# Sequence block with S5, GLA, attention, cross-attention and feed-forward in split fp32r

A Trainium2 kernel in Tile, and a series of changes to it. Each change is traced through the code, then its result is given.

The kernel normalises eight 128-token tiles, runs three gated branches (S5, GLA and dilated attention), merges them, and then adds cross-attention and a feed-forward stage. Each operand of `gemm` is split into a high and a low fp32r part, and `gemm` accumulates three products per K step in one PSUM bank. `Stream` loads weights through three `raw` slots on the SP queue and splits them into two-slot `whi` and `wlo` tiles, with the copy on the Scalar engine and the subtraction by default on the Vector engine. Generators in `Sides` and the `spend` clock place side work between the K steps. The framework's semaphores on tile accesses order the engines, and the slot counts of each tag bound how far loads run ahead.

## The inputs

The reference program's inputs, by name, type and shape:

~~~text
x: float32 [1, 1024, 1024]
mem: float32 [1, 256, 1024]
g_mix: float32 [1, 1024]
w_in: float32 [1, 1024, 9744]
s5_a_re: float32 [1, 32, 64]
s5_a_im: float32 [1, 32, 64]
s5_log_step: float32 [1, 32]
s5_b_re: float32 [1, 32, 64, 16]
s5_b_im: float32 [1, 32, 64, 16]
s5_c_re: float32 [1, 32, 16, 64]
s5_c_im: float32 [1, 32, 16, 64]
s5_d: float32 [1, 512]
w_glu: float32 [1, 512, 512]
b_glu: float32 [1, 512]
w_gla_gate: float32 [1, 16, 256]
b_gla_gate: float32 [1, 256]
g_gla_out: float32 [1, 128]
w_branch: float32 [1, 3, 512, 1024]
w_out: float32 [1, 1024, 1024]
g_mem: float32 [1024]
g_cross: float32 [1, 1024]
w_xq: float32 [1, 1024, 1024]
w_xkv: float32 [1, 1024, 2048]
w_xo: float32 [1, 1024, 1024]
g_mlp: float32 [1, 1024]
w_up: float32 [1, 1024, 4096]
w_down: float32 [1, 4096, 1024]
g_final: float32 [1024]
~~~

## The kernel

This version passes the check below. Parts that the changes do not touch are left out, as marked.

~~~python
import math
from contextlib import ExitStack
import numpy as np
import concourse.bass as bass
import concourse.tile as tile
from concourse import mybir
F32 = mybir.dt.float32
F32R = mybir.dt.float32r
U8 = mybir.dt.uint8
AF = mybir.ActivationFunctionType
ALU = mybir.AluOpType
AX = mybir.AxisListType
PSUM = bass.MemoryType.PSUM
DRAM = bass.MemoryType.DRAM
P = 128
D = 1024
SEQ = 1024
NT = SEQ // P
KD = D // P
FF = 4096
MEM = 256
EPS = 1e-6
C_U, C_GQ, C_GK, C_GV, C_LR, C_AQ, C_AK, C_AV, C_GT = 0, 512, 768, 1024, 1536, 2064, 3600, 5136, 6672
LEVELS = (64, 32, 16, 8, 4, 2, 1)
DIL = (1, 4, 8)
L5 = 8
NCH = SEQ // L5
MW = 5
QS_POOL = 0
PR_ACT = 0
NI = 6
N_WARM = 14
GV_AT = 1
DEF2 = 4
OUT = (NT, P, KD, P)
NWAIT = 2
NSUB = 2
S5_SAVED = {"GTr": [4, 128], "GTi": [4, 128], "CLr": [576], "CLi": [576], "Tz": [8, 128], "ctab": [516], "stab": [516]}
MAGIC = 12582912.0
PI2 = (6.28125, 0.0019350051879882812, 2 * math.pi - 6.28125 - 0.0019350051879882812)
PI_IN = float(np.nextafter(np.float32(math.pi), np.float32(0)))
RATE = {"s5prep": 0.5, "s5a": 0.9, "gprep": 0.7, "gla": 1.0, "s5b": 1.0, "att": 0.8, "merge": 0.7, "tail": 1.8, "loadx": 0.1, "cross": 2.0, "cross2": 2.0, "norm1": 0.8, "norm2": 1.8, "yb": 0.8}
GLA_PRE = (0, 2, 4, 6, 8)
GLA_L0 = 4
GLA_SP = 2
GLA_LV = (0, 2, 4, 6)
GLA_OUT = (0, 2, 4, 5, 7, 9)
GLA_O1 = 4
GLA_PER = 16
GATES_EARLY = [(1, j) for j in range(4)] + [(0, j) for j in range(4)] + [(2, 0)]
MARKS = []
class Sides:
    def __init__(self):
        self.live = []
    def add(self, gen, rate):
        s = [gen, rate, 0.0]
        self.live.append(s)
        return s
    def tick(self, w=1.0):
        for s in list(self.live):
            s[2] += s[1] * w
            while s[2] >= 1.0 and s in self.live:
                s[2] -= 1.0
                self._step(s)
    def _step(self, s):
        try:
            next(s[0])
        except StopIteration:
            self.live.remove(s)
    def finish(self, s):
        while s in self.live:
            self._step(s)
def body(tc, I, out, dbg=None, stop=None):
    nc = tc.nc
    PE, V, S, G, SP = nc.tensor, nc.vector, nc.scalar, nc.gpsimd, nc.sync
    es = ExitStack()
    uid = [0]
    def T(pool, shape, tag, dt=F32, bufs=None):
        uid[0] += 1
        return pool.tile(shape, dt, tag=tag, name=f"{tag}_{uid[0]}", bufs=bufs)
    def tap(name, ap):
        if dbg is not None and name in dbg:
            SP.dma_start(dbg[name], ap)
    def pool(name, **kw):
        return tc.tile_pool(name=name, bufs=1, **kw)
    def open_pool(name, **kw):
        cm = pool(name, **kw)
        p = cm.__enter__()
        return p, lambda: cm.__exit__(None, None, None)
# ... lines 90 to 93 left out
    pm = es.enter_context(tc.tile_pool(name="pm", bufs=3, space=PSUM))
    pq = es.enter_context(tc.tile_pool(name="pq", bufs=5, space=PSUM))
    dr = es.enter_context(tc.tile_pool(name="dr", bufs=1, space=DRAM))
    es.enter_context(tc.manual_schedule())
    def mtile(shape):
        return T(pm, shape, "m")
    def qtile(shape):
        return T(pq, shape, "q")
    def tt(eng, o, a, b, op):
        return eng.tensor_tensor(out=o, in0=a, in1=b, op=op)
    def mul(o, a, b, eng=None):
        return tt(eng or V, o, a, b, ALU.mult)
    def add(o, a, b, eng=None):
        return tt(eng or V, o, a, b, ALU.add)
    def sub(o, a, b, eng=None):
        return tt(eng or V, o, a, b, ALU.subtract)
    def ts(o, a, s1, op0, s2=None, op1=None, eng=None):
        kw = {} if op1 is None else dict(op1=op1)
        return (eng or V).tensor_scalar(out=o, in0=a, scalar1=s1, scalar2=s2, op0=op0, **kw)
    def stt(o, a, s, b, op0, op1):
        return V.scalar_tensor_tensor(out=o, in0=a, scalar=s, in1=b, op0=op0, op1=op1)
    def act(o, a, f, **kw):
        return S.activation(o, a, f, **kw)
    def f(ap):
        return ap.bitcast(F32)
    def split(hi, lo, src, eng=None):
        S.copy(hi, src)
        sub(lo, src, f(hi), eng=eng)
    last = [""]
    def mark(nm):
        if dbg is not None:
            MARKS.append((nm, last[0]))
    def mm(o, l, r, start=True, stop=True):
        i = PE.matmul(o, l, r, start=start, stop=stop)
        last[0] = i.ins.name if hasattr(i, 'ins') else getattr(i, 'name', '')
    npool, close_n = open_pool("n0", side="right")
    xs = []
    def p0_x(t, q):
        x = T(npool, [P, KD, P], "x", bufs=4)
        q.dma_start(x, I["x"][t])
        xs.append(x)
    p0_x(0, SP)
    gv = T(cst, [P, 5, KD], "gv")
    G.dma_start(gv, I["c_g"])
    ident = T(cst, [P, P], "ident")
    S.dma_start(ident, I["c_ident"])
    lmask = T(cst, [P, 7 * 64], "lmask", U8)
    mhalf = T(cst, [P, 8], "mhalf")
    V.memset(mhalf, -0.5)
    act(T(cst, [P, 8], "warm"), mhalf, AF.Sigmoid)
    ones = T(cst, [P, P], "ones")
    V.memset(ones, 1.0)
    hsum = T(cst, [P, 2], "hsum")
    V.memset(hsum, 0.0)
    V.memset(hsum[0:64, 0:1], 1.0)
    V.memset(hsum[64:128, 1:2], 1.0)
    def tr(o, a):
        n = a.shape[0]
        PE.transpose(o, a, ident[:n, :n])
    A_hi = T(slot, [P, KD * SEQ], "A_hi", F32R)
    A_lo = T(slot, [P, KD * SEQ], "A_lo", F32R)
    H = [a.rearrange("p (k n) -> p k n", k=KD) for a in (A_hi, A_lo)]
    H2 = [a.rearrange("p (h k n) -> p h k n", h=2, k=KD) for a in (A_hi, A_lo)]
    sides = Sides()
    state = {}
    blocks = []
    def plan(src):
        blocks.append(src if isinstance(src, list) else [src])
    def kp(ap):
        return ap.rearrange("(k p) c -> p k c", p=P)
    w_in = I["w_in"]
    def win(c0, n=256):
        plan(kp(w_in[:, c0:c0 + n]))
    for j in range(2):
        win(C_LR + 264 * j, 264)
    for c in (C_U, C_U + 256, C_GQ, C_GK):
        win(c)
    for i, (n, j) in enumerate(GATES_EARLY):
        if i == GV_AT:
            win(C_GV)
# ... lines 174 to 188 left out
    for j in range(2):
        plan(kp(I["w_branch"][2, :, 512 * j:512 * (j + 1)]))
    for nm, nb in (("w_out", 4), ("w_xkv", 8), ("w_xq", 4), ("w_xo", 4)):
        for j in range(nb):
            plan(kp(I[nm][:, 256 * j:256 * (j + 1)]))
    NB = FF // 256
    for j in range(NB + 1):
# ... lines 196 to 199 left out
    HB = 1056
    class Stream:
        def __init__(self):
            self.i = 0
            self.n_load = 0
            self.raw = []
            self.hl = {}
            self.todo = []
            for x in range(3):
                if x == 2:
                    p0_x(1, SP)
                self.load()
            p0_x(2, SP)
            self.begin(0)
        def load(self):
            i, half = divmod(self.n_load, 2)
            self.n_load += 1
            if i >= len(blocks):
                return
            src = blocks[i]
            k, c = src[0].shape[1], sum(x.shape[2] for x in src)
            r = T(wp, [P, HB], "raw", bufs=3)
            v = r[:, :k // 2 * c].rearrange("p (k c) -> p k c", k=k // 2)
            a = 0
            for x in src:
                SP.dma_start(v[:, :, a:a + x.shape[2]], x[:, half * (k // 2):(half + 1) * (k // 2), :])
                a += x.shape[2]
            self.raw.append(r)
        def begin(self, i):
            if i >= len(blocks):
                return
            src = blocks[i]
            k, c = src[0].shape[1], sum(x.shape[2] for x in src)
            hi = T(wp, [P, 2 * HB], "whi", F32R, bufs=2)
            lo = T(wp, [P, 2 * HB], "wlo", F32R, bufs=2)
            self.hl[i] = (hi, lo, k, c)
            n = k * c
            for q in range(4):
                self.todo.append((hi[:, q * n // 4:(q + 1) * n // 4], lo[:, q * n // 4:(q + 1) * n // 4], q, n // 4))
        def tick(self, eng=None):
            if self.todo:
                hi, lo, q, n = self.todo.pop(0)
                a = (q % 2) * n
                split(hi, lo, self.raw[0][:, a:a + n], eng)
                if q % 2:
                    self.raw.pop(0)
                    self.load()
        def next(self, ahead=True):
            i = self.i
            self.i += 1
            while self.todo:
                self.tick()
            if ahead:
                self.begin(i + 1)
            hi, lo, k, c = self.hl.pop(i)
            return [x[:, :k * c].rearrange("p (k c) -> p k c", k=k) for x in (hi, lo)]
    ws = Stream()
    clock = [0.0, 0]
    TICK = 1280.0
    late = []
    def defer(fn, n=1):
        late.append((clock[1] + n, fn))
    def flush():
        while late:
            late.pop(0)[1]()
    def spend(ns):
        clock[0] += ns
        while clock[0] >= TICK:
            clock[0] -= TICK
            clock[1] += 1
            while late and late[0][0] <= clock[1]:
                late.pop(0)[1]()
            if clock[1] % 2 == 0:
                ws.tick()
            sides.tick()
    def gemm(ps, lhs, rhs, K):
        for k in range(K):
            lh, ll = lhs(k)
            rh, rl = rhs(k)
            n = 1
            for d in rh.shape[1:]:
                n *= d
            ns = max(107.0, n / 2.4)
            mm(ps, lh, rh, start=(k == 0), stop=False)
            mm(ps, lh, rl, start=False, stop=False)
            mm(ps, ll, rh, start=False, stop=(k == K - 1))
            if k < K - 1:
                spend(3 * ns)
        clock[0] += 3 * ns
    def both(fn):
        return lambda k: (fn(0, k), fn(1, k))
    def rstd(r, ss, n, width):
        ts(r, ss, 1.0 / n, ALU.mult, EPS, ALU.add, eng=G)
        tt(G, r, r, mhalf[:, :width], ALU.pow)
    def root_a(ss):
        n = ss[0].shape[1] // P
        ps = qtile([P, 4])
        for t in range(n):
            for i, a in enumerate(ss):
                mm(ps[:, t:t + 1], a[:, t * P:(t + 1) * P], ones[:, 0:1], start=(i == 0), stop=(i == len(ss) - 1))
        r = T(ev, [P, 4], "rs4", bufs=3)[:, :n]
        ts(r, ps[:, :n], EPS, ALU.add)
        tt(G, r, r, mhalf[:, :n], ALU.pow)
        return r
    def root_b(r, dg):
        n = r.shape[1]
        dg = dg.rearrange("p (t n) -> p t n", n=P)
        mul(dg, ident.unsqueeze(1).to_broadcast([P, n, P]), r.unsqueeze(2).to_broadcast([P, n, P]))
        ps = qtile([P, n * P])
        mm(ps, ones, dg.rearrange("p t n -> p (t n)"))
        return ps
    def tile_sq(p, x, g, n=1):
        sq = T(p, [P, KD, P], "sq", bufs=n)
        act(sq, x, AF.Square, scale=1.0 / 32)
        red = T(p, [P, P], "red", bufs=2)
        V.tensor_reduce(out=red, in_=sq.rearrange("p k n -> p n k"), op=ALU.add, axis=AX.X)
        mul(x, x, g.unsqueeze(2).to_broadcast([P, KD, P]), eng=G)
        return red
    def tile_scale(x, rs):
        for q in range(2):
            c = x[:, 4 * q:4 * q + 4, :]
            mul(c, c, rs.unsqueeze(1).to_broadcast([P, 4, P]))
    def tile_split(dst, x, t):
        for q in range(2):
            k = slice(4 * q, 4 * q + 4)
            split(dst[0][:, k, t * P:(t + 1) * P], dst[1][:, k, t * P:(t + 1) * P], x[:, k, :])
    gin, close_gin = open_pool("gin")
    gob = T(gin, [P, P], "gob")
    lm32 = T(npool, [P, 7 * 64], "lm32")
    wg = T(gin, [16, 256], "wg")
    bg = T(gin, [P, 2], "bg")
    hs = {}
    def p0_a(t):
        hs[t] = tile_sq(npool, xs[t], gv[:, 0], 2)
    def p0_m(t):
        hs[t] = root_a([hs[t]])
    def p0_r(t):
        hs[t] = root_b(hs[t], T(npool, [P, P], "rs", bufs=2))
    def p0_s(t):
        tile_scale(xs[t], hs.pop(t))
    def p0_b(t):
        tile_split(H, xs[t], t)
    RG_d = T(dr, [P, NT, 512], "RG_d")
    U_d = T(dr, [P, 32, L5, 16], "U_d")
    GT_d = T(dr, [3, KD, P, SEQ], "GT_d")
    YB_d = [T(dr, [P, 4, SEQ], f"YB_d{x}", F32R) for x in range(2)]
    M1_d = T(dr, [KD, P, SEQ], "M1_d")
    s5_d = {n: [T(dr, [P] + w, f"{n}_d{q}") for q in range(4)] for n, w in S5_SAVED.items()}
    LR = T(gin, [P, NT, 16], "LR")
    def r_evac(j, t, ps):
        c0, n = (16, 248) if j == 0 else (0, 264)
        d0 = 0 if j == 0 else 248
        if j == 0:
            S.copy(LR[:, t, :], ps[:, 0:16])
        sg = T(ev, [P, 512], "e1", bufs=2)[:, :n]
        act(sg, ps[:, c0:c0 + n], AF.Sigmoid)
        rg = T(ev, [P, 512], "e2", bufs=2)[:, :n]
        mul(rg, ps[:, c0:c0 + n], sg)
        a = 0
        while a < n:
            b = min(n, a + P - (d0 + a) % P)
            o = (d0 + a) % P
            mul(rg[:, a:b], rg[:, a:b], gob[:, o:o + b - a], eng=G)
            a = b
        SP.dma_start(RG_d[:, t, d0:d0 + n], rg)
    rho = T(cst, [P, 16], "rho")
    def s5a(p, prm):
        N = 16
        def t_(n=N):
            return T(p, [P, n], f"s5t{uid[0]}")
        are, aim, lst, dD, i32, Br, Bi, Cr, Ci = prm
        yield
        D0 = T(p, [32, N, 16], "D0")
        mul(D0, dD.unsqueeze(2).to_broadcast([32, N, 16]), i32.unsqueeze(1).to_broadcast([32, N, 16]))
        step, er, th = t_(), t_(), t_()
        act(step, lst, AF.Exp)
# ... lines 376 to 384 left out
        n_, a_, b_ = t_(), t_(), t_()
        ts(n_, th, 1.0 / (2 * math.pi), ALU.mult, MAGIC, ALU.add)
        ts(n_, n_, MAGIC, ALU.subtract)
        stt(a_, n_, -PI2[0], th, ALU.mult, ALU.add)
        stt(a_, n_, -PI2[1], a_, ALU.mult, ALU.add)
        stt(a_, n_, -PI2[2], a_, ALU.mult, ALU.add)
        ts(a_, a_, PI_IN, ALU.min, -PI_IN, ALU.max)
        sn, cs = t_(), t_()
# ... lines 393 to 462 left out
        for qd in range(4):
# ... lines 464 to 467 left out
            def lamB(o, a, b, eng):
                mul(o, a[:, js, 7::-1].unsqueeze(3).to_broadcast(w4),
                    b[:, js, :].unsqueeze(2).to_broadcast(w4), eng=eng)
# ... lines 471 to 491 left out
            def lamC(o, a, b, eng):
                mul(o, a[:, js, :].unsqueeze(3).to_broadcast(w9),
                    b[:, js, :].unsqueeze(2).to_broadcast(w9), eng=eng)
# ... lines 495 to 497 left out
            yield
            sub(CLr, CLr, ct)
            ct = T(p, [P, 4, 9, 16], "ct", bufs=2)
            lamC(CLi, PWr, Ci, V)
            lamC(ct, PWi, Cr, G)
            yield
            fl = lambda a: a.rearrange("p a b c -> p (a b c)")
            stt(fl(CLi), fl(CLi), -1.0, fl(ct), ALU.mult, ALU.subtract)
            G.dma_start(s5_d["CLr"][qd], fl(CLr))
            G.dma_start(s5_d["CLi"][qd], fl(CLi))
            yield
            ps = qtile([32, 4, P])
            for j in range(4):
                mm(ps[:, j, :], Bdr[:, j0 + j, :], CLr[:, j, 0:8, :].rearrange("p t c -> p (t c)"), stop=False)
                mm(ps[:, j, :], Bdi[:, j0 + j, :], CLi[:, j, 0:8, :].rearrange("p t c -> p (t c)"), start=False)
            yield
            add(Kpad[:, :, 112:128], ps[:, :, 0:16], D0[:, js, :])
            S.copy(Kpad[:, :, 128:240], ps[:, :, 16:128])
            for s in range(L5):
                for x in range(2):
                    SP.dma_start(s5_d["Tz"][qd][s * 16:(s + 1) * 16, x::2, :],
                                 Kpad[x * 16:(x + 1) * 16, :, (7 - s) * 16:(7 - s) * 16 + 128])
            yield
# ... lines 521 to 524 left out
            V.tensor_copy(ctab[:, :, 1], rc[:, js])
            V.tensor_copy(stab[:, :, 1], rs[:, js])
            n = 1
            while n < NCH:
                d, a = slice(n + 1, 2 * n + 1), slice(1, n + 1)
                wb = [P, 4, n]
                bc, bs = (x[:, :, n:n + 1].to_broadcast(wb) for x in (ctab, stab))
                mul(ctab[:, :, d], ctab[:, :, a], bc)
                mul(x1[:, :, :n], stab[:, :, a], bs)
                sub(ctab[:, :, d], ctab[:, :, d], x1[:, :, :n])
                mul(stab[:, :, d], ctab[:, :, a], bs)
                mul(x1[:, :, :n], stab[:, :, a], bc)
                add(stab[:, :, d], stab[:, :, d], x1[:, :, :n])
                n *= 2
                if n in (8, 32, 64):
                    yield
            G.dma_start(s5_d["ctab"][qd], ctab.rearrange("p a b -> p (a b)"))
            G.dma_start(s5_d["stab"][qd], stab.rearrange("p a b -> p (a b)"))
            yield
    prm = T(gin, [P, 4 * D], "GV")
    s5prm = [prm[:, 16 * i:16 * (i + 1)] for i in range(3)] + [prm[0:32, 16 * i:16 * (i + 1)] for i in (3, 4)] \
        + [prm[:, 256 * i:256 * (i + 1)].rearrange("p (a b) -> p a b", a=16) for i in range(1, 5)]
    def late_loads():
        G.dma_start(gob, I["g_gla_out"].partition_broadcast(P))
        yield
        G.dma_start(lm32, I["c_lmask"])
        G.dma_start(wg, I["w_gla_gate"])
        G.dma_start(bg, I["b_gla_gate"])
        yield
        G.dma_start(s5prm[0], I["s5_a_re"])
        G.dma_start(s5prm[1], I["s5_a_im"])
        yield
        for x in range(2):
            G.dma_start(s5prm[2][x * 64:(x + 1) * 64, :], I["s5_log_step"][x].partition_broadcast(64))
        yield
        G.dma_start(s5prm[3], I["s5_d"])
        G.dma_start(s5prm[4], I["c_id16"])
        yield
        for i, nm in enumerate(("s5_b_re", "s5_b_im", "s5_c_re", "s5_c_im")):
            G.dma_start(s5prm[5 + i], I[nm])
            yield
    lload = late_loads()
    wps = mtile([P, 512])
    for i in range(N_WARM):
        mm(wps[:, :P], ones, ones)
    def p1_gemm(t, j):
        w = w01[j]
        ps = mtile([P, 264])
        gemm(ps, both(lambda x, k: H[x][:, k, t * P:(t + 1) * P]), both(lambda x, k: w[x][:, k, :]), KD)
        r_evac(j, t, ps)
    p0_a(0)
    ws.tick()
    p0_m(0)
    ws.tick()
    p0_r(0)
    p0_s(0)
    p0_x(3, SP)
    p0_b(0)
    ws.tick()
    ws.tick()
    p0_a(1)
    w01 = [ws.next()]
    ws.tick()
    ws.tick()
    next(lload)
    gemms = []
    for t in range(NT):
        gemms += [(t, j) for j in range(2 if t < NI else 1)]
    plan1 = {}
    def at(i, fn, t):
        plan1.setdefault(max(i, 0), []).append((fn, t))
    for t in range(1, NT):
        c = min(gemms.index((t, 0)), 2 * NI) - (t > 2)
        if t > 1:
            at(c - 4, p0_a, t)
        at(c - 2, p0_m, t)
        at(c - 1, p0_r, t)
        at(c - 1, p0_s, t)
        at(c - 1, p0_b, t)
        if t + 3 < NT:
            at(c, lambda x: p0_x(x, SP), t + 3)
    for i, (t, j) in enumerate(gemms):
        for fn, x in plan1.get(i, []):
            fn(x)
        if i == 1:
            w01.append(ws.next(ahead=False))
        p1_gemm(t, j)
        if j == 0:
            next(lload, None)
    ws.begin(2)
    for _ in lload:
        pass
    V.tensor_copy(lmask, lm32)
    close_n()
    s5ap, close_s5a = open_pool("s5a", side="right")
    sd_s5a = sides.add(s5a(s5ap, s5prm), RATE["s5prep"])
    for t in range(NI, NT):
        for _ in range(4 // (NT - NI)):
            ws.tick()
        p1_gemm(t, 1)
    tap("hT_hi", f(A_hi))
    def fm(w, evac, rhs, nf=2, nh=2, K=KD, width=512, mid=None):
        for h in range(nh):
            for fi in range(nf):
                if h == 1 and fi == 0 and mid is not None:
                    mid()
                ps = mtile([P, width])
                gemm(ps, both(lambda x, k: w[x][:, k, fi * P:(fi + 1) * P]), both(lambda x, k: rhs(x, k, h)), K)
                evac(fi, h, ps)
    def fmH(w, evac):
        fm(w, evac, lambda x, k, h: H[x][:, k, h * 512:(h + 1) * 512])
    def tm(w, evac, lhs, n=256, K=KD, nt=NT, pre=None):
        for t in range(nt):
            if pre is not None:
                pre(t)
            ps = mtile([P, n])
            gemm(ps, both(lambda x, k: lhs(x, k, t)), both(lambda x, k: w[x][:, k, :]), K)
            evac(t, ps)
    alt = [0]
    def cp(o, a):
        alt[0] ^= 1
        if alt[0]:
            S.copy(o, a)
        else:
            V.tensor_copy(o, a)
    def s5b(p, GH):
        got = [{} for _ in range(5)]
        def load(qd, names):
            if qd > 3:
                return
            for n in names:
                two = n in ("Ut", "ctab", "stab")
                t = got[qd][n] = T(p, [P, 8, P] if n == "Ut" else [P] + S5_SAVED[n], n, bufs=2 if two else 1)
                G.dma_start(t, U_d[:, 8 * qd:8 * qd + 8].rearrange("p g s c -> p g (s c)") if n == "Ut" else s5_d[n][qd])
        load(0, ("Ut", "GTr", "GTi", "ctab", "stab"))
        yield
# ... lines 661 to 663 left out
        for qd in range(4):
# ... lines 665 to 668 left out
            for q in range(2):
                ps = qtile([P, 4, P])
                for k in range(4):
                    g_ = 4 * q + k
# ... lines 673 to 675 left out
            SS = []
# ... lines 677 to 718 left out
            CL = [cur[n].rearrange("p (a b) -> p a b", a=4) for n in ("CLr", "CLi")]
# ... lines 720 to 740 left out
    def gla_prep(p, B):
        LRT = [T(ev, [16, 512], "e1", bufs=2) for q in range(2)]
# ... lines 743 to 782 left out
    def gla(p, B, GQ, GK, GV):
# ... lines 784 to 787 left out
        def tpair(tp, base):
            sl = slice(tp * 256, (tp + 1) * 256)
            b, q_, k_ = B[:, :, sl], GQ[:, :, sl], GK[:, :, sl]
            s = {}
            def at(tick, fn):
                ev_list.append((base + tick, len(ev_list), fn))
            def e0():
# ... lines 795 to 801 left out
            def e1():
                mul(s["Qe"], s["Qe"], q_)
                act(s["Ke"], s["Ke"], AF.Exp, scale=1.0 / 16)
            def e2():
                Ke = s["Ke"]
                mul(Ke[:, 1, :], Ke[:, 1, :], k_[:, 1, :], eng=G)
                mul(Ke[:, 0, :], Ke[:, 0, :], k_[:, 0, :])
# ... lines 809 to 817 left out
            def e4():
                s["KeT"] = T(p, [P, 4, P], "KeT", bufs=2)
                S.copy(s["KeT"], s["pst"])
                s["ST"] = T(p, [P, 8, P], "ST", bufs=2)
                mul(s["ST"], s["dg"].rearrange("p a x -> p (a x)").unsqueeze(2).to_broadcast([P, 8, P]),
                    ident.unsqueeze(1).to_broadcast([P, 8, P]))
            for i, fn in enumerate((e0, e1, e2, e3, e4)):
                at(GLA_PRE[i], fn)
            def level(li, Hh, l0):
# ... lines 827 to 829 left out
                def ea():
                    E = r["E"] = T(p, [P, 2, 256], "E", bufs=2)
                    ev_ = r["ev"] = E.rearrange("p h (b x n) -> p h b x n", x=2, n=Hh)
                    ref = bv[:, :, :, 0, Hh - 1:Hh].to_broadcast([P, 2, nb, Hh])
                    sub(ev_[:, :, :, 1, :], bv[:, :, :, 1, :], ref, eng=G)
                    sub(ev_[:, :, :, 0, :], ref, bv[:, :, :, 0, :])
                    act(E, E, AF.Exp, scale=1.0 / 16)
                def eb():
                    E = r["E"]
# ... lines 839 to 846 left out
                def ec():
                    ps = r["pl"] = qtile([P, 8, 64])
                    for t in range(2):
                        for hp in range(2):
                            a = t * 2 + hp
                            mm(ps[:, 2 * a:2 * a + 2, :], r["Kt"][:, hp, t * P:(t + 1) * P],
                               r["Qt"][:, hp, :, t * 64:(t + 1) * 64])
                def ed():
                    n1 = 64 // Hh
                    V.copy_predicated(
                        s["ST"].rearrange("p h (b x n) -> p h b x n", x=2, n=Hh)[:, :, :, 1, :],
                        lmask[:, li * 64:(li + 1) * 64].rearrange("p (b n) -> p b n", n=Hh).unsqueeze(1).to_broadcast([P, 8, n1, Hh]),
                        r["pl"].rearrange("p h (b n) -> p h b n", n=Hh))
# ... lines 860 to 890 left out
                def oc():
                    o1 = r["o1"] = T(ev, [P, 4, P], "e2", bufs=2)
                    mul(o1, r["po"], r["st"][:, 4:8].unsqueeze(2).to_broadcast([P, 4, P]))
                def od():
                    o2 = r["o1"].rearrange("p h d -> p (h d)")
                    mul(o2, o2, r["rg"], eng=G)
                def oe():
                    pt = r["pt"] = qtile([P, 4, P])
                    for h in range(4):
                        tr(pt[:, h, :], r["o1"][:, h, :])
                def of():
                    hi = T(p, [P, 4, P], "sp_hi", F32R)
                    lo = T(p, [P, 4, P], "sp_lo", F32R)
                    split(hi, lo, r["pt"])
                    for x, y in enumerate((hi, lo)):
                        G.dma_start(YB_d[x][:, :, tg * P:(tg + 1) * P], y)
# ... lines 907 to 920 left out
    def u_evac(j):
        ub = T(gin, [P, 16, L5, 16], "GK" if j else "GQ")
        def fn(s, ps):
            cp(ub[:, :, s, :], ps.rearrange("p (g c) -> p g c", c=16))
            if s == L5 - 1:
                SP.dma_start(U_d[:, 16 * j:16 * (j + 1)], ub)
        return fn
# ... lines 928 to 931 left out
    GQ = T(gin, [P, 2, SEQ], "GQ")
    GK = T(gin, [P, 2, SEQ], "GK")
    GV = T(gin, [P, NT, 512], "GV")
    GB = T(gin, [P, 2, SEQ], "B")
    fmH(ws.next(), lambda fi, h, ps: act(GQ[:, fi, h * 512:(h + 1) * 512], ps, AF.Copy, scale=0.125))
    fmH(ws.next(), lambda fi, h, ps: S.copy(GK[:, fi, h * 512:(h + 1) * 512], ps))
    def gate_evac(n, j):
        def fn(fi, h, ps):
            o = T(ev, [P, 512], "e3", bufs=3)
            cp(o, ps)
            SP.dma_start(GT_d[n, 2 * j + fi, :, h * 512:(h + 1) * 512], o)
        return fn
# ... lines 944 to 953 left out
    def p2():
# ... lines 955 to 960 left out
        GH = state["GH"] = [T(ghp, [P, 4, SEQ], f"GH{x}", F32R) for x in range(2)]
# ... lines 962 to 977 left out
    YA = [T(ypool, [P, 4, SEQ], f"YA{x}", F32R) for x in range(2)]
    def glu_evac(fi, h, ps):
        sl = slice(h * 512, (h + 1) * 512)
        sg = T(ev, [P, 512], "e1", bufs=2)
        act(sg, ps, AF.Sigmoid, bias=bgl[:, fi:fi + 1])
        y = T(ev, [P, 512], "e2", bufs=2)
        add(y, f(GH[0][:, fi, sl]), f(GH[1][:, fi, sl]))
        mul(y, y, sg)
        defer(lambda: split(YA[0][:, fi, sl], YA[1][:, fi, sl], y))
    fm(ws.next(), glu_evac, lambda x, k, h: GH[x][:, k, h * 512:(h + 1) * 512], nf=4, K=4)
    tap("YA_hi", f(YA[0]))
    def yb_load():
        for k in range(4):
            for x in range(2):
                G.dma_start(GH[x][:, k, :], YB_d[x][:, k, :])
                yield
# ... lines 994 to 996 left out
    LOOK = 3
    def branch(n, j, Y, src, dst, sig=None):
        flush()
        seq = [(fi, h) for h in range(2) for fi in range(4)]
# ... lines 1001 to 1029 left out
    def dst0(fi, h, ps, lg, m):
        m0 = state["m0", fi, h] = T(ypool, [P, 512], "m0", bufs=8)
        mul(m0, ps, lg)
    def dst1(j):
        def dst(fi, h, ps, lg, m):
            o = T(ev, [P, 512], "e2", bufs=2)
            mul(o, ps, lg)
            add(o, o, state["m0", fi, h], eng=G)
            SP.dma_start(M1_d[4 * j + fi, :, h * 512:(h + 1) * 512], o)
        return dst
# ... lines 1040 to 1052 left out
    def perm(ap, d):
        return ap if d == 1 else ap.rearrange("p (r m) -> p m r", r=d)
    def nat(ap, d):
        return ap if d == 1 else ap.rearrange("p (m r) -> p m r", r=d)
# ... lines 1057 to 1082 left out
        def stB(h, b):
            pr, kb, n = res[h, b]
            ps = qtile([P, 2, P])
            for i in range(n):
                tr(ps[:, i, :], pr[:, i * P:(i + 1) * P])
            pt = T(apool, [P, 2, P], "pt", bufs=2)
            S.copy(pt[:, :n, :], ps[:, :n, :])
            res[h, b] = (pt, kb, n)
# ... lines 1091 to 1114 left out
    def merge(ip, O):
# ... lines 1116 to 1118 left out
        for g in range(3):
            d = DIL[g]
            L = T(opool, [16, 2, P], f"L{g}")
# ... lines 1122 to 1133 left out
        N = [16, P]
# ... lines 1135 to 1138 left out
        def nv(g, w):
            d = DIL[g]
            return Lt[g][:, w, :] if d == 1 else Lt[g][:, w, :].rearrange("a (r m) -> a m r", r=d)
        def nn(t, g):
            d = DIL[g]
            return t if d == 1 else t.rearrange("a (m r) -> a m r", r=d)
# ... lines 1145 to 1162 left out
        def wload(u):
            h, c = units[u]
            wbs[u] = []
            for g in range(3):
                w = T(opool, [P, 256], f"wb{g}", bufs=2)
                SP.dma_start(w, W_d[ip][g][h * 8 + 2 * c:h * 8 + 2 * c + 2, :].rearrange("a n -> (a n)").partition_broadcast(P))
                wbs[u].append(w)
# ... lines 1170 to 1178 left out
            def ov(g):
                d = DIL[g]
                return O[g][:, h, :].rearrange("p (r m) -> p m r", r=d)[:, c * (256 // d):(c + 1) * (256 // d), :]
# ... lines 1182 to 1189 left out
    QS = -(float(P) ** -0.5)
    def att_side(ip, g, h, q, k, v, O, Os, st):
        yield from att(ip, g, h, q, k, v, O, st)
# ... lines 1193 to 1197 left out
    for ip in range(2):
        Os_prev, Os = Os, []
        for g in range(3):
            d = DIL[g]
            st = T(apool, [P, 2, 2, 8], "st", bufs=2)
            def qk_block(h):
# ... lines 1204 to 1207 left out
                qk = T(apool, [P, 2, SEQ], "qk", bufs=2)
                def fn(fi, h, ps):
                    if d == 1:
                        o, i_ = qk[:, fi, h * 512:(h + 1) * 512], ps
                    else:
                        m = 512 // d
                        o = qk[:, fi, :].rearrange("p (r m) -> p r m", r=d)[:, :, h * m:(h + 1) * m]
                        i_ = ps.rearrange("p (m r) -> p r m", r=d)
                    if fi:
                        cp(o, i_)
                    else:
                        act(o, i_, AF.Copy, scale=QS)
                fmH(ws.next(), fn)
                return qk
            def vl(x, kk, b):
                if g == 0:
                    return H[x][:, kk, b * P:(b + 1) * P]
                if g == 1:
                    r, bb = b // 2, b % 2
                    return H[x][:, kk, bb * 512 + r:(bb + 1) * 512:4]
                return H[x][:, kk, b::8]
# ... lines 1229 to 1237 left out
            O = T(o0pool if g == 0 else opool, [P, 2, SEQ], f"O{g}", bufs=2 if g == 0 else 1)
# ... lines 1239 to 1247 left out
    def load_x(X):
        for t in range(NT):
            S.dma_start(X[:, t], I["x"][t])
            yield
    def p4():
# ... lines 1253 to 1262 left out
        YC = state["YC"] = [T(yp, [P, 4, SEQ], f"YC{x}", F32R) for x in range(2)]
        for h in range(2):
            for k in range(4):
                sl = slice(h * 512, (h + 1) * 512)
                split(YC[0][:, k, sl], YC[1][:, k, sl], O0s[k // 2][:, k % 2, sl])
                if k % 2:
                    yield
        close_o0()
    sd_mg = sides.add(p4(), RATE["tail"])
    for j in (1, 2, 3):
        fmH(ws.next(), gate_evac(2, j))
    while "YC" not in state:
        sides._step(sd_mg)
    mark("br2")
    YC, X, close_y, close_x = (state[x] for x in ("YC", "X", "close_y", "close_x"))
    tap("YC_hi", f(YC[0]))
    def m_src(j):
        def src(fi, h):
            m = T(ev, [P, 512], f"e{1 + fi % 2}", bufs=2)
            SP.dma_start(m, M1_d[4 * j + fi, :, h * 512:(h + 1) * 512])
            return m
        return src
    def dst2(j):
        def dst(fi, h, ps, lg, m):
            mul(lg, ps, lg)
            add(m, lg, m, eng=G)
            defer(lambda: split(H2[0][:, h, 4 * j + fi, :], H2[1][:, h, 4 * j + fi, :], m), DEF2)
        return dst
    for j in range(2):
# ... lines 1292 to 1296 left out
    close_y()
    mark("w_out")
    kvpool, close_kv = open_pool("kv")
    KT = [T(kvpool, [P, 4, MEM], f"kv{x}") for x in range(2)]
    VM = [T(kvpool, [P, D], f"kv{2 + x}") for x in range(2)]
    mpool, close_m = open_pool("mem")
    MT = [T(mpool, [P, KD, MEM], f"MT{x}", F32R) for x in range(2)]
    def mem_norm():
        for t in range(2):
            x = T(mpool, [P, KD, P], "x")
            G.dma_start(x, I["mem"][t])
            yield
            red = tile_sq(mpool, x, gv[:, 1])
            yield
            rs = root_a([red])
            yield
            yield
            rs = root_b(rs, red)
            yield
            tile_scale(x, rs)
            yield
            tile_split(MT, x, t)
            yield
    sd_mem = sides.add(mem_norm(), 0.2)
    SCN = 1.0 / 32
    def tn(ap):
        return ap.rearrange("p (t n) -> p t n", n=P)
    def residual(a, b, d, ps, SS):
        c = X[:, a // P:b // P, d, :]
        add(c, c, tn(ps))
        if d == 0:
            act(tn(SS[:, a:b]), c, AF.Square, scale=SCN)
            return
        q = T(ev, [P, 512], "e3", bufs=3)[:, :b - a]
        act(tn(q), c, AF.Square, scale=SCN)
        add(SS[:, a:b], SS[:, a:b], q, eng=G)
    def res_gemm(nb, pieces, rhs, SS, last, ready=None):
        for j in range(nb):
            w = ws.next()
            for pi, (a, b) in enumerate(pieces):
                for fi in range(2):
                    if j == 0 and ready is not None:
                        ready(pi, fi)
                    ps = mtile([P, b - a])
                    gemm(ps, both(lambda x, k: w[x][:, k, fi * P:(fi + 1) * P]), both(lambda x, k: rhs(x, k, pi)), KD)
                    residual(a, b, 2 * j + fi, ps, SS)
                if j == nb - 1:
                    last(pi)
    def norms(pieces, SS, RS, g, got):
        for pi, (a, b) in enumerate(pieces):
            while got["in"] <= pi:
                yield
            for _ in range(NWAIT):
                yield
            rs = root_a([SS[:, a:b]])
            yield
            yield
            rs = root_b(rs, SS[:, a:b])
            yield
            S.copy(RS[:, a:b], rs)
            for d in range(KD):
                h = T(ev, [P, 512], f"e{1 + d % 2}", bufs=2)[:, :b - a]
                stt(tn(h), X[:, a // P:b // P, d, :], g[:, d:d + 1], tn(RS[:, a:b]), ALU.mult, ALU.mult)
                o = slice(a % 512, a % 512 + b - a)
                hi, lo = (x[:, a // 512, d, o] for x in H2)
                S.copy(hi, h)
                sub(lo, h, f(hi), eng=G if d % NSUB else V)
                yield
            got["out"] = pi + 1
    HALVES = [(0, 512), (512, 1024)]
    THIRDS = [(0, 512), (512, 768), (768, 1024)]
    def got_piece(got):
        def fn(pi):
            got["in"] = pi + 1
        return fn
    SS1 = T(mpool, [P, SEQ], "SS")
    RS1 = T(mpool, [P, SEQ], "RS")
    got1 = {"in": 0, "out": 0}
    sd_n = sides.add(norms(HALVES, SS1, RS1, gv[:, 2], got1), RATE["norm1"])
    res_gemm(4, HALVES, lambda x, k, pi: H2[x][:, pi, k, :], SS1, got_piece(got1))
    sides.finish(sd_mem)
    mark("norm1")
    mark("xkv")
    for j in range(4):
        fm(ws.next(), lambda fi, h, ps: cp(KT[j // 2][:, 2 * (j % 2) + fi, :], ps), lambda x, k, h: MT[x][:, k, :], nh=1, width=MEM)
    for j in range(4):
        tm(ws.next(), lambda t, ps: cp(VM[t][:, 256 * j:256 * (j + 1)], ps),
           lambda x, k, t: MT[x][:, k, t * P:(t + 1) * P], nt=2)
    close_m()
# ... lines 1386 to 1388 left out
    QX = [T(cpool, [P, 8, 512], f"qx{x}") for x in range(2)]
    OX = []
    SC = 1.0 / 16
    cross = {"done": 0}
    def cross_attention():
        units = [(p, h) for p in range(4) for h in range(4)]
        KS = [a[:, :8 * MEM].rearrange("p (k m) -> p k m", k=8) for a in (A_hi, A_lo)]
        VS = [a[:, 8 * MEM:16 * MEM].rearrange("p (t d) -> p t d", t=2) for a in (A_hi, A_lo)]
        qs, sc, pr_, pt_, po_ = {}, {}, {}, {}, {}
        def ksplit(h):
            split(*(x[:, 2 * h:2 * h + 2, :] for x in KS), KT[h // 2][:, 2 * (h % 2):2 * (h % 2) + 2, :])
        def vsplit(n):
            t, c = n % 2, slice(n // 2 * 512, n // 2 * 512 + 512)
            split(*(x[:, t, c] for x in VS), VM[t][:, c])
        def qsplit(u):
            if u >= len(units):
# ... lines 1405 to 1424 left out
        def cS(u):
            ps = sc[u]
            st = T(ev, [P, 4, 2], "cst", bufs=4)
            V.tensor_reduce(out=st[:, 0, :], in_=ps, op=ALU.max, axis=AX.X)
            ts(st[:, 1, :], st[:, 0, :], -SC, ALU.mult)
            sc[u] = ps, st
        def cE(u):
            ps, st = sc.pop(u)
            pr = T(ev, [P, 2, MEM], "e3", bufs=3)
            for t in range(2):
                act(pr[:, t, :], ps[:, t, :], AF.Exp, scale=SC, bias=st[:, 1, t:t + 1], accum_out=st[:, 2, t:t + 1])
            pr_[u] = pr, st
        def cS2(u):
            pr, st = pr_[u]
            V.reciprocal(st[:, 3, :], st[:, 2, :])
            for t in range(2):
                if PR_ACT:
                    act(pr[:, t, :], pr[:, t, :], AF.Copy, scale=st[:, 3, t:t + 1])
                else:
                    ts(pr[:, t, :], pr[:, t, :], st[:, 3, t:t + 1], ALU.mult)
# ... lines 1445 to 1490 left out
        yield
        def stage(fn, u):
            if 0 <= u < len(units):
                fn(u)
# ... lines 1495 to 1506 left out
    def begin_cross():
        cross["side"] = sides.add(cross_attention(), RATE["cross"])
    for j in range(4):
        fm(ws.next(), lambda fi, h, ps: cp(QX[h][:, 2 * j + fi, :], ps),
           lambda x, k, h: H2[x][:, h, k, :], mid=begin_cross if j == 3 else None)
    mark("cross")
    def ready(pi, fi):
        cross["side"][1] = RATE["cross2"]
        while cross["done"] < (2, 3, 4)[pi]:
            sides._step(cross["side"])
        if pi == 0 and fi == 0:
            mark("xo")
# ... lines 1519 to 1521 left out
    def last_xo(pi):
        if pi == 0:
            state["sd_n2"] = sides.add(norms(THIRDS, SS2, T(kvpool, [P, SEQ], "kv0"), gv[:, 3], got2), RATE["norm2"])
        got2["in"] = pi + 1
    res_gemm(4, THIRDS, lambda x, k, pi: OX[pi - 1][:, x, k, :] if pi else H2[x][:, 1, k, :], SS2, last_xo, ready)
# ... lines 1527 to 1533 left out
    def up(j):
        a = [T(fpool, [P, 2, SEQ], f"ac{x}", F32R, bufs=2) for x in range(2)]
        def evac(fi, h, ps):
            r = T(ev, [P, 512], "e1", bufs=2)
            act(r, ps, AF.Relu)
            mul(r, r, r)
            sl = slice(h * 512, (h + 1) * 512)
            defer(lambda: split(a[0][:, fi, sl], a[1][:, fi, sl], r))
        fm(ws.next(), evac, lambda x, k, h: H2[x][:, h, k, :],
           mid=(lambda: sides.finish(sd_n2)) if j == 0 else None)
        acts[j] = a
    SS3 = T(kvpool, [P, SEQ], "kv1")
    RS3 = T(kvpool, [P, SEQ], "kv2")
    def store(t, q, n, eng):
        k = slice(q, q + n)
        eng.dma_start(out[t][:, k, :], X[:, t, k, :])
    def fin(a, b, ss, quick):
        r4 = root_a(ss)
        yield
        yield
        ps = root_b(r4, RS3[:, a:b])
        yield
        for t in range(a // P, b // P):
            rs = ps[:, t * P - a:(t + 1) * P - a]
            for q in range(0, KD, 4):
                w = [P, 4, P]
                mul(X[:, t, q:q + 4, :], X[:, t, q:q + 4, :], rs.unsqueeze(1).to_broadcast(w), eng=V)
                store(t, q, 4, (SP, S)[q // 4] if quick else SP)
                yield
    def down(j, last):
        a_ = acts.pop(j)
        w = ws.next()
        for a, b in (THIRDS if last else HALVES):
            ss = []
            for d in range(KD):
                ps = qtile([P, b - a])
                gemm(ps, both(lambda x, k: w[x][:, k, d * P:(d + 1) * P]),
                     both(lambda x, k: a_[x][:, k, a:b]), 2)
                c = X[:, a // P:b // P, d, :]
                if not last:
                    add(c, c, tn(ps))
                    continue
# ... lines 1576 to 1579 left out
                act(tn(q), c, AF.Square, scale=SCN)
                if 0 < d < KD - 1:
                    add(SS3[:, a:b], SS3[:, a:b], q, eng=G)
                ts(c, c, gv[:, 4, d:d + 1], ALU.mult)
            if last:
                g = fin(a, b, [SS3[:, a:b], q], b == SEQ)
# ... lines 1586 to 1603 left out
def _consts():
# ... lines 1605 to 1625 left out
    return {"c_ident": np.eye(P, dtype=np.float32), "c_lmask": lm.reshape(P, 7 * 64), "c_bias": bias,
            "c_id16": np.tile(np.eye(16, dtype=np.float32), (2, 1))}
# ... lines 1628 to 1645 left out
def kernel(**inputs):
# ... lines 1647 to 1650 left out
    for name, a in _layout(inputs).items():
        arrays[f"in_{name}_dram"] = a
        args[name] = nc.dram_tensor(f"in_{name}_dram", a.shape, mybir.dt.from_np(a.dtype), kind="ExternalInput").ap()
    out = nc.dram_tensor("out_0_dram", OUT, F32, kind="ExternalOutput").ap()
# ... lines 1655 to 1659 left out
~~~

## The check

Each version is built for the chip and then run in the instruction-level simulator with its race detector on. The run must end, and the outputs must be finite and agree with the reference within bounds. A version can fail by a data race (a PSUM bank conflict among them), a semaphore race, a deadlock, NaN or inf, wrong values, a read of memory that it has not written, or a refusal by the build. The simulator fills memory that was never written with NaN and refuses most reads of bytes that still belong to an earlier tile. Tile gives a tile its slot at its first write; tiles of one tag take their slots in the order in which the code first writes them, while other ready work may be reordered; a deadlock over slots is found when the kernel is built.

## Change 1, to the kernel above

~~~diff
--- before.py
+++ after.py
@@ -301,12 +301,14 @@
         ts(r, ps[:, :n], EPS, ALU.add)
         tt(G, r, r, mhalf[:, :n], ALU.pow)
         return r
-    def root_b(r, dg):
+    def diag(r, dg):
         n = r.shape[1]
-        dg = dg.rearrange("p (t n) -> p t n", n=P)
-        mul(dg, ident.unsqueeze(1).to_broadcast([P, n, P]), r.unsqueeze(2).to_broadcast([P, n, P]))
-        ps = qtile([P, n * P])
-        mm(ps, ones, dg.rearrange("p t n -> p (t n)"))
+        mul(dg.rearrange("p (t n) -> p t n", n=P), ident.unsqueeze(1).to_broadcast([P, n, P]),
+            r.unsqueeze(2).to_broadcast([P, n, P]))
+        return dg
+    def root_b(dg):
+        ps = qtile([P, dg.shape[1]])
+        mm(ps, ones, dg)
         return ps
     def tile_sq(p, x, g, n=1):
         sq = T(p, [P, KD, P], "sq", bufs=n)
@@ -333,8 +335,10 @@
         hs[t] = tile_sq(npool, xs[t], gv[:, 0], 2)
     def p0_m(t):
         hs[t] = root_a([hs[t]])
+    def p0_d(t):
+        hs[t] = diag(hs[t], T(npool, [P, P], "rs", bufs=2))
     def p0_r(t):
-        hs[t] = root_b(hs[t], T(npool, [P, P], "rs", bufs=2))
+        hs[t] = root_b(hs[t])
     def p0_s(t):
         tile_scale(xs[t], hs.pop(t))
     def p0_b(t):
@@ -545,37 +549,42 @@
     s5prm = [prm[:, 16 * i:16 * (i + 1)] for i in range(3)] + [prm[0:32, 16 * i:16 * (i + 1)] for i in (3, 4)] \
         + [prm[:, 256 * i:256 * (i + 1)].rearrange("p (a b) -> p a b", a=16) for i in range(1, 5)]
     def late_loads():
-        G.dma_start(gob, I["g_gla_out"].partition_broadcast(P))
-        yield
-        G.dma_start(lm32, I["c_lmask"])
-        G.dma_start(wg, I["w_gla_gate"])
-        G.dma_start(bg, I["b_gla_gate"])
-        yield
-        G.dma_start(s5prm[0], I["s5_a_re"])
-        G.dma_start(s5prm[1], I["s5_a_im"])
+        SP.dma_start(gob, I["g_gla_out"].partition_broadcast(P))
+        yield
+        SP.dma_start(lm32, I["c_lmask"])
+        SP.dma_start(wg, I["w_gla_gate"])
+        SP.dma_start(bg, I["b_gla_gate"])
+        yield
+        SP.dma_start(s5prm[0], I["s5_a_re"])
+        SP.dma_start(s5prm[1], I["s5_a_im"])
         yield
         for x in range(2):
-            G.dma_start(s5prm[2][x * 64:(x + 1) * 64, :], I["s5_log_step"][x].partition_broadcast(64))
-        yield
-        G.dma_start(s5prm[3], I["s5_d"])
-        G.dma_start(s5prm[4], I["c_id16"])
+            SP.dma_start(s5prm[2][x * 64:(x + 1) * 64, :], I["s5_log_step"][x].partition_broadcast(64))
+        yield
+        SP.dma_start(s5prm[3], I["s5_d"])
+        SP.dma_start(s5prm[4], I["c_id16"])
         yield
         for i, nm in enumerate(("s5_b_re", "s5_b_im", "s5_c_re", "s5_c_im")):
-            G.dma_start(s5prm[5 + i], I[nm])
+            SP.dma_start(s5prm[5 + i], I[nm])
             yield
     lload = late_loads()
     wps = mtile([P, 512])
     for i in range(N_WARM):
         mm(wps[:, :P], ones, ones)
-    def p1_gemm(t, j):
+    def p1_gemm(t, j, i):
         w = w01[j]
         ps = mtile([P, 264])
-        gemm(ps, both(lambda x, k: H[x][:, k, t * P:(t + 1) * P]), both(lambda x, k: w[x][:, k, :]), KD)
+        def lhs(k):
+            for fn, x in plan1.get((i, k), []):
+                fn(x)
+            return [h[:, k, t * P:(t + 1) * P] for h in H]
+        gemm(ps, lhs, both(lambda x, k: w[x][:, k, :]), KD)
         r_evac(j, t, ps)
     p0_a(0)
     ws.tick()
     p0_m(0)
     ws.tick()
+    p0_d(0)
     p0_r(0)
     p0_s(0)
     p0_x(3, SP)
@@ -591,24 +600,23 @@
     for t in range(NT):
         gemms += [(t, j) for j in range(2 if t < NI else 1)]
     plan1 = {}
-    def at(i, fn, t):
-        plan1.setdefault(max(i, 0), []).append((fn, t))
-    for t in range(1, NT):
+    def at(i, k, fn, t):
+        plan1.setdefault((max(i, 0), k), []).append((fn, t))
+    for t in range(NT):
         c = min(gemms.index((t, 0)), 2 * NI) - (t > 2)
         if t > 1:
-            at(c - 4, p0_a, t)
-        at(c - 2, p0_m, t)
-        at(c - 1, p0_r, t)
-        at(c - 1, p0_s, t)
-        at(c - 1, p0_b, t)
-        if t + 3 < NT:
-            at(c, lambda x: p0_x(x, SP), t + 3)
+            at(c - 4, 0, p0_a, t)
+        if t > 0:
+            at(c - 3, 2, p0_m, t)
+            at(c - 2, 6, p0_d, t)
+            for fn in (p0_r, p0_s, p0_b):
+                at(c - 1, 0, fn, t)
+        if t + 4 < NT:
+            at(c - 1, 0, lambda x: p0_x(x, SP), t + 4)
     for i, (t, j) in enumerate(gemms):
-        for fn, x in plan1.get(i, []):
-            fn(x)
         if i == 1:
             w01.append(ws.next(ahead=False))
-        p1_gemm(t, j)
+        p1_gemm(t, j, i)
         if j == 0:
             next(lload, None)
     ws.begin(2)
@@ -621,7 +629,7 @@
     for t in range(NI, NT):
         for _ in range(4 // (NT - NI)):
             ws.tick()
-        p1_gemm(t, 1)
+        p1_gemm(t, 1, None)
     tap("hT_hi", f(A_hi))
     def fm(w, evac, rhs, nf=2, nh=2, K=KD, width=512, mid=None):
         for h in range(nh):
@@ -1311,7 +1319,7 @@
             rs = root_a([red])
             yield
             yield
-            rs = root_b(rs, red)
+            rs = root_b(diag(rs, red))
             yield
             tile_scale(x, rs)
             yield
@@ -1351,7 +1359,9 @@
             rs = root_a([SS[:, a:b]])
             yield
             yield
-            rs = root_b(rs, SS[:, a:b])
+            rs = diag(rs, SS[:, a:b])
+            yield
+            rs = root_b(rs)
             yield
             S.copy(RS[:, a:b], rs)
             for d in range(KD):
@@ -1551,7 +1561,7 @@
         r4 = root_a(ss)
         yield
         yield
-        ps = root_b(r4, RS3[:, a:b])
+        ps = root_b(diag(r4, RS3[:, a:b]))
         yield
         for t in range(a // P, b // P):
             rs = ps[:, t * P - a:(t + 1) * P - a]
~~~

It splits `root_b` into `diag` and `root_b`, moves `late_loads` to the SP queue, and issues the first-phase norm steps and `p0_x(t + 4)` from inside `gemm`'s K loop. Two things are to be checked: whether `p0_x(t + 4)` follows the last read of `xs[t]` in the four-slot `x` tag, and whether `p0_b(t)` writes `H` before `p1_gemm` of tile `t` reads it.

Tag `x` has four slots, and `p0_x(0)` to `p0_x(3)` fill them before the loop. Tile `t + 4` therefore takes the slot of `xs[t]`, whose last reader is `tile_split` in `p0_b(t)`. With `NI = 6`, `c` is 0, 2, 4, 5 for tiles 0 to 3, so the loads of tiles 4 to 7 sit at keys (0, 0), (1, 0), (3, 0) and (4, 0). `p0_b(0)` is issued before the loop. For tiles 1 to 3 `p0_b` has the same key and is appended first. Each slot wait points at earlier instructions. The `late_loads` tiles are the first of their tags, so their loads on SP wait for no reader, and `gob` is issued before the first `RG_d` store.

`p0_b(1)` to `p0_b(7)` run at gemms 1, 3, 4, 6, 8, 10, 10, while `p1_gemm` first reads those tiles at gemms 2, 4, 6, 8, 10, 12, 13. The tracked write of `H` comes first each time.

The `root_a` matmuls, at step 2, now fall inside an open `gemm` group; those of `root_b`, at step 0, come just before the group's first matmul. `qtile` and `mtile` are different banks, and the Trainium skill (PSUM — Partial Sum Buffer) limits what a group's first matmul clears to the bank it writes, so the partial sums survive.

Verdict: it passes the check.

Result: the version passed the check.

## Change 2, to the kernel above

~~~diff
--- before.py
+++ after.py
@@ -116,9 +116,9 @@
         return S.activation(o, a, f, **kw)
     def f(ap):
         return ap.bitcast(F32)
-    def split(hi, lo, src, eng=None):
+    def split(hi, lo, src):
         S.copy(hi, src)
-        sub(lo, src, f(hi), eng=eng)
+        sub(lo, src, f(hi))
     last = [""]
     def mark(nm):
         if dbg is not None:
@@ -236,11 +236,11 @@
             n = k * c
             for q in range(4):
                 self.todo.append((hi[:, q * n // 4:(q + 1) * n // 4], lo[:, q * n // 4:(q + 1) * n // 4], q, n // 4))
-        def tick(self, eng=None):
+        def tick(self):
             if self.todo:
                 hi, lo, q, n = self.todo.pop(0)
                 a = (q % 2) * n
-                split(hi, lo, self.raw[0][:, a:a + n], eng)
+                split(hi, lo, self.raw[0][:, a:a + n])
                 if q % 2:
                     self.raw.pop(0)
                     self.load()
@@ -308,17 +308,15 @@
         ps = qtile([P, n * P])
         mm(ps, ones, dg.rearrange("p t n -> p (t n)"))
         return ps
-    def tile_sq(p, x, g, n=1):
-        sq = T(p, [P, KD, P], "sq", bufs=n)
+    def tile_sq(p, x):
+        sq = T(p, [P, KD, P], "sq", bufs=1 if p is not npool else 2)
         act(sq, x, AF.Square, scale=1.0 / 32)
         red = T(p, [P, P], "red", bufs=2)
         V.tensor_reduce(out=red, in_=sq.rearrange("p k n -> p n k"), op=ALU.add, axis=AX.X)
-        mul(x, x, g.unsqueeze(2).to_broadcast([P, KD, P]), eng=G)
         return red
-    def tile_scale(x, rs):
-        for q in range(2):
-            c = x[:, 4 * q:4 * q + 4, :]
-            mul(c, c, rs.unsqueeze(1).to_broadcast([P, 4, P]))
+    def tile_scale(x, rs, g):
+        for k in range(KD):
+            stt(x[:, k, :], x[:, k, :], g[:, k:k + 1], rs, ALU.mult, ALU.mult)
     def tile_split(dst, x, t):
         for q in range(2):
             k = slice(4 * q, 4 * q + 4)
@@ -330,13 +328,13 @@
     bg = T(gin, [P, 2], "bg")
     hs = {}
     def p0_a(t):
-        hs[t] = tile_sq(npool, xs[t], gv[:, 0], 2)
+        hs[t] = tile_sq(npool, xs[t])
     def p0_m(t):
         hs[t] = root_a([hs[t]])
     def p0_r(t):
         hs[t] = root_b(hs[t], T(npool, [P, P], "rs", bufs=2))
     def p0_s(t):
-        tile_scale(xs[t], hs.pop(t))
+        tile_scale(xs[t], hs.pop(t), gv[:, 0])
     def p0_b(t):
         tile_split(H, xs[t], t)
     RG_d = T(dr, [P, NT, 512], "RG_d")
@@ -567,50 +565,50 @@
     wps = mtile([P, 512])
     for i in range(N_WARM):
         mm(wps[:, :P], ones, ones)
+    p0_a(0)
+    p0_m(0)
+    p0_r(0)
+    p0_s(0)
+    ws.tick()
+    ws.tick()
+    p0_x(3, SP)
+    p0_b(0)
+    ws.tick()
+    ws.tick()
+    w01 = [ws.next()]
+    p0_a(1)
+    p0_m(1)
+    p0_r(1)
+    p0_s(1)
+    ws.tick()
+    ws.tick()
+    p0_a(2)
+    p0_m(2)
     def p1_gemm(t, j):
         w = w01[j]
         ps = mtile([P, 264])
         gemm(ps, both(lambda x, k: H[x][:, k, t * P:(t + 1) * P]), both(lambda x, k: w[x][:, k, :]), KD)
         r_evac(j, t, ps)
-    p0_a(0)
-    ws.tick()
-    p0_m(0)
-    ws.tick()
-    p0_r(0)
-    p0_s(0)
-    p0_x(3, SP)
-    p0_b(0)
-    ws.tick()
-    ws.tick()
-    p0_a(1)
-    w01 = [ws.next()]
-    ws.tick()
-    ws.tick()
     next(lload)
-    gemms = []
     for t in range(NT):
-        gemms += [(t, j) for j in range(2 if t < NI else 1)]
-    plan1 = {}
-    def at(i, fn, t):
-        plan1.setdefault(max(i, 0), []).append((fn, t))
-    for t in range(1, NT):
-        c = min(gemms.index((t, 0)), 2 * NI) - (t > 2)
-        if t > 1:
-            at(c - 4, p0_a, t)
-        at(c - 2, p0_m, t)
-        at(c - 1, p0_r, t)
-        at(c - 1, p0_s, t)
-        at(c - 1, p0_b, t)
+        p1_gemm(t, 0)
+        if t == 0:
+            w01.append(ws.next(ahead=False))
         if t + 3 < NT:
-            at(c, lambda x: p0_x(x, SP), t + 3)
-    for i, (t, j) in enumerate(gemms):
-        for fn, x in plan1.get(i, []):
-            fn(x)
-        if i == 1:
-            w01.append(ws.next(ahead=False))
-        p1_gemm(t, j)
-        if j == 0:
-            next(lload, None)
+            p0_a(t + 3)
+        if t + 3 < NT:
+            p0_m(t + 3)
+        if t + 2 < NT:
+            p0_r(t + 2)
+        if t + 1 < NT:
+            p0_b(t + 1)
+        if t + 2 < NT:
+            p0_s(t + 2)
+        if t + 4 < NT:
+            p0_x(t + 4, SP)
+        if t < NI:
+            p1_gemm(t, 1)
+        next(lload, None)
     ws.begin(2)
     for _ in lload:
         pass
@@ -1306,14 +1304,14 @@
             x = T(mpool, [P, KD, P], "x")
             G.dma_start(x, I["mem"][t])
             yield
-            red = tile_sq(mpool, x, gv[:, 1])
+            red = tile_sq(mpool, x)
             yield
             rs = root_a([red])
             yield
             yield
             rs = root_b(rs, red)
             yield
-            tile_scale(x, rs)
+            tile_scale(x, rs, gv[:, 1])
             yield
             tile_split(MT, x, t)
             yield
~~~

It folds the gain into `tile_scale` through `stt`, drops the `eng` arguments of `split` and `tick`, and replaces the `plan1` schedule with an explicit loop. Two things are to be checked: whether each tile's `p0_a`, `p0_m`, `p0_r`, `p0_s`, `p0_b` precede its `p1_gemm` within the `x`, `red` and `rs` slots, and whether `stt` applies gain and `rs` exactly once per element.

Trip `t` issues `p0_a(t + 3)`, `p0_m(t + 3)`, `p0_r(t + 2)`, `p0_b(t + 1)`, `p0_s(t + 2)` and `p0_x(t + 4, SP)`. A tile u from 3 on gets its sum at trip u-3, its scale at u-2, its split at u-1 and its gemm at u; tiles 0 to 2 start before the loop. `p0_a(t + 3)` takes the `red` slot of tile t+1, which `p0_m(t + 1)` read earlier. Each `rs` tile is read by the matmul in its own `root_b`. `p0_x(t + 4, SP)` takes the slot of `xs[t]`, last read by `p0_b(t)` before trip `t`. No slot waits on later code.

`tile_sq` squares the raw `x` and no longer multiplies it. `tile_scale` issues eight `stt` calls on disjoint `x[:, k, :]`, each computing x times `g[:, k:k + 1]` times `rs`. `p0_s(t)` and `mem_norm` call it once per tile, so both factors enter once. Only `rs` is in PSUM, within the single PSUM tensor input that the Trainium skill (PSUM — Partial Sum Buffer) allows a VectorE instruction.

Verdict: it passes the check.

Result: the version passed the check.

## Change 3, on top of change 1

~~~diff
--- before.py
+++ after.py
@@ -549,23 +549,23 @@
     s5prm = [prm[:, 16 * i:16 * (i + 1)] for i in range(3)] + [prm[0:32, 16 * i:16 * (i + 1)] for i in (3, 4)] \
         + [prm[:, 256 * i:256 * (i + 1)].rearrange("p (a b) -> p a b", a=16) for i in range(1, 5)]
     def late_loads():
-        SP.dma_start(gob, I["g_gla_out"].partition_broadcast(P))
-        yield
-        SP.dma_start(lm32, I["c_lmask"])
-        SP.dma_start(wg, I["w_gla_gate"])
-        SP.dma_start(bg, I["b_gla_gate"])
-        yield
-        SP.dma_start(s5prm[0], I["s5_a_re"])
-        SP.dma_start(s5prm[1], I["s5_a_im"])
+        G.dma_start(gob, I["g_gla_out"].partition_broadcast(P))
+        yield
+        G.dma_start(lm32, I["c_lmask"])
+        G.dma_start(wg, I["w_gla_gate"])
+        G.dma_start(bg, I["b_gla_gate"])
+        yield
+        G.dma_start(s5prm[0], I["s5_a_re"])
+        G.dma_start(s5prm[1], I["s5_a_im"])
         yield
         for x in range(2):
-            SP.dma_start(s5prm[2][x * 64:(x + 1) * 64, :], I["s5_log_step"][x].partition_broadcast(64))
-        yield
-        SP.dma_start(s5prm[3], I["s5_d"])
-        SP.dma_start(s5prm[4], I["c_id16"])
+            G.dma_start(s5prm[2][x * 64:(x + 1) * 64, :], I["s5_log_step"][x].partition_broadcast(64))
+        yield
+        G.dma_start(s5prm[3], I["s5_d"])
+        G.dma_start(s5prm[4], I["c_id16"])
         yield
         for i, nm in enumerate(("s5_b_re", "s5_b_im", "s5_c_re", "s5_c_im")):
-            SP.dma_start(s5prm[5 + i], I[nm])
+            G.dma_start(s5prm[5 + i], I[nm])
             yield
     lload = late_loads()
     wps = mtile([P, 512])
~~~

It moves the `late_loads` transfers from the SP queue back to the GpSimd queue, leaving the split `diag`/`root_b` and the in-`gemm` schedule in place. Two things are to be checked: whether the load of `gob` completes before `r_evac`'s GpSimd multiply reads it, and whether all loads into `lm32` and `s5prm` are issued and ordered before `lmask`'s copy, `close_n` and `s5a` depend on them.

`next(lload)` stands before the loop over `gemms`, and `r_evac` first runs at the end of the first `p1_gemm`. On the GpSimd queue the load of `gob` is thus issued ahead of `mul(rg[:, a:b], rg[:, a:b], gob[:, o:o + b - a], eng=G)`. Queue position does not show that the bytes have landed. The multiply reads a tracked tile and waits for the load's completion semaphore, whose full increment means all data landed, by the Trainium skill (DMA: Bandwidth & Descriptors). `gob` is a fresh tile, so its load waits for no reader and no circle forms.

`late_loads` has nine yields: five, then four in its last loop. One `next` before the loop and one for each of the eight `j == 0` gemms reach the ninth, by which every transfer is issued. `V.tensor_copy(lmask, lm32)` follows and waits for `lm32`, and `close_n()` comes after that read. The `s5prm` views lie in `gin`, which `close_n()` leaves open, in columns 0 to 79 and 256 to 1279 without overlap. `s5a` is added last and reads tracked writes.

Verdict: it passes the check.

Result: the version passed the check.
